# A change to a kernel

A Trainium2 kernel in raw Bass. Each change is traced through the code before it is run; then its result is given, and at the end why.

## The inputs

From the reference program:

~~~python
D_MODEL = 1024
BATCH = 1
SEQ = 512
DEPTH = 1
CTX_LEN = 256
GRID_W = 64
CONV_DIM = D_MODEL
CONV_K = 31
SSM_EXPAND = 2
SSM_INNER = SSM_EXPAND * D_MODEL
SSM_HEAD_DIM = 64
SSM_HEADS = SSM_INNER // SSM_HEAD_DIM
SSM_GROUPS = 8
SSM_HPG = SSM_HEADS // SSM_GROUPS
SSM_STATE = 128
SSM_CONV_K = 5
SSM_CHUNK = 128
SSM_GN = SSM_GROUPS * SSM_STATE
XBC_DIM = SSM_INNER + 2 * SSM_GN
D_FF = 4 * D_MODEL
N_BRANCH = 2
COL_XBC = 0
COL_DT = COL_XBC + XBC_DIM
COL_Z = COL_DT + 2 * SSM_HEADS
COL_GLU = COL_Z + SSM_INNER
COL_GATE = COL_GLU + 2 * CONV_DIM
PROJ_DIM = COL_GATE + N_BRANCH * D_MODEL
EPS = 1e-6
F32 = jnp.float32
_first_inputs = first_inputs
_narrow_inputs = first_inputs
HEAD_DIM = 64
RWKV_HEADS = 8
RWKV_WIDTH = RWKV_HEADS * HEAD_DIM
ATT_Q_HEADS = 8
ATT_KV_HEADS = 2
ATT_GROUP = ATT_Q_HEADS // ATT_KV_HEADS
ATT_WIDTH = ATT_Q_HEADS * HEAD_DIM
KV_WIDTH = ATT_KV_HEADS * HEAD_DIM
WINDOW = 128
BLOCK = 128
DECAY_LORA = 32
ICLR_LORA = 32
GATE_LORA = 96
def setup_inputs(seed=0):
    out = dict(first_inputs(seed))
    for name, value in second_inputs(seed + 1).items():
        if name != "x":
            out[name + "_2"] = value
    for name, value in third_inputs(seed + 2).items():
        if name != "x":
            out[name + "_3"] = value
    return out
def setup_inputs(seed=0):
    import zlib
    import numpy as np
    out = dict(_drawn_inputs(seed))
    spreads = {}
    factors = {'ssm_d': 8.0,
     'gm_ln_g_3': 25.981,
     'gm_ln_b_3': 28.152,
     'gm_b_s_3': 26.518,
     'fox_b_f_3': 48.616,
     'final_norm_g_3': 21.494,
     'ffn_norm_g_3': 3.256,
     'fox_w_o_3': 13.679,
     'ffn_conv_b_3': 3.16,
     'fox_w_qkvf_3': 4.993}
    for name, (base, spread) in spreads.items():
        noise = np.random.default_rng([zlib.crc32(name.encode()), seed]).standard_normal(out[name].shape)
        drawn = base * np.exp(spread * noise) if base else spread * noise
        out[name] = __import__('jax').numpy.asarray(drawn.astype(out[name].dtype))
    for name, factor in factors.items():
        out[name] = (out[name] * factor).astype(out[name].dtype)
    return out
~~~

## The kernel

This version passes the check below. Parts that the changes do not touch are left out, as marked.

~~~python
import math
from contextlib import ExitStack, contextmanager
# ... lines 3 to 8 stand in the diff
P = 128
D = 1024
DB = D // P
T = 512
TC = 256
EPS = 1e-6
RING = 4
SLOT = 2048
class Order:
    def __init__(self, eng, sem):
        self.eng, self.sem, self.n = eng, sem, 0
        self.at = None
# ... lines 21 to 24 left out
    def wait(self, mark):
        if self.at is None:
            self.eng.wait_ge(self.sem, mark)
        else:
            i, base, per = self.at
            self.eng.wait_ge(self.sem, i * per + mark)
    def then(self, ins):
        self.wait(self.tick(ins))
    @contextmanager
    def loop(self, iters, per):
        base = self.n
        with self.eng.Fori(0, iters) as i:
            self.at = (i, base, per)
            yield i
            assert self.n - base == per, (self.n - base, per)
        self.at = None
        self.n = base + per * iters
# ... lines 42 to 49 stand in the diff
        self.sems.append(self.nc.alloc_semaphore(f"{self.name}_{name}"))
        return self.sems[-1]
    def close(self):
        self.nc.clear_and_free_semaphores(self.sems)
        self.nc.all_engine_barrier()
        self.ctx.close()
class Job:
    def __init__(self, w, rhs, kb, cols, parts=1, by="act", m=P, ready=None, tokens=False):
        self.tokens = tokens
        self.ready = ready
        self.w, self.rhs, self.kb, self.cols, self.parts, self.by, self.m = w, rhs, kb, cols, parts, by, m
        self.steps = w.shape[1] // cols * parts
        self.nb = 1 if tokens else max(1, cols // P)
        self.units = self.nb * len(rhs)
        assert kb * cols <= SLOT and kb * P * parts == w.shape[0] and RING % parts == 0
        self.full, self.rest = divmod(self.steps, RING)
    def blocks(self, s):
        return s // self.parts * self.units
class Stream:
    def __init__(self, st, jobs, act_banks, dve_banks):
        self.st, self.jobs = st, jobs
        self.ring = [st.sb(f"weights{s}", [P, SLOT]) for s in range(RING)]
        self.landed = [st.sem(f"weights_landed{s}") for s in range(RING)]
        self.products = st.sem("products_done")
        self.banks = {"act": act_banks, "dve": dve_banks}
        self.emptied = {"act": st.sem("banks_emptied_by_scalar"), "dve": st.sem("banks_emptied_by_vector")}
        step = unit = 0
        done = {"act": 0, "dve": 0}
# ... lines 78 to 84 left out
    def _fill(self, sp, j, s, i, free_at):
        if free_at is not None:
            sp.wait_ge(self.products, free_at)
        group = i * (RING // j.parts) + s // j.parts
        part = s % j.parts
        src = j.w.rearrange("(k p) n -> p k n", p=P)[:, part * j.kb:(part + 1) * j.kb, bass.ds(group * j.cols, j.cols)]
        slot = (j.step0 + s) % RING
        dst = self.ring[slot][:, 0:j.kb * j.cols].rearrange("p (k n) -> p k n", k=j.kb)
        sp.dma_start(dst, src).then_inc(self.landed[slot], 16)
# ... lines 94 to 97 left out
    def load(self, sp, j):
        self.load_first(sp, j)
        self.load_rest(sp, j)
# ... lines 101 to 108 left out
    def _step(self, pe, j, s, i):
        g = j.step0 + s
        slot = g % RING
        pe.wait_ge(self.landed[slot], i * 16 + (g // RING + 1) * 16)
        w = self.ring[slot][:, 0:j.kb * j.cols].rearrange("p (k n) -> p k n", k=j.kb)
        part = s % j.parts
        banks, emptied = self.banks[j.by], self.emptied[j.by]
# ... lines 116 to 132 left out
    def multiply(self, pe, j):
        assert j.full <= 1 or j.blocks(RING) % len(self.banks[j.by]) == 0
        if j.full > 1:
            with pe.Fori(0, j.full) as i:
                for s in range(RING):
                    self._step(pe, j, s, i)
        elif j.full:
            for s in range(RING):
                self._step(pe, j, s, 0)
        for s in range(j.rest):
            self._step_rest(pe, j, s)
    def _step_rest(self, pe, j, s):
        self._step(pe, j, s, j.full)
    def open_banks(self, eng, by):
        eng.sem_inc(self.emptied[by], len(self.banks[by]))
    def _empty(self, eng, j, s, i, take):
        if s % j.parts != j.parts - 1:
            return
        for b in range(j.nb):
            for q in range(len(j.rhs)):
                u = j.blocks(s) + b * len(j.rhs) + q
                banks = self.banks[j.by]
                eng.wait_ge(self.products, i * (RING * j.units) + (j.unit0 + s * j.units + b * len(j.rhs) + q + 1))
                bank = banks[(j.block0 + u) % len(banks)][0:j.m, 0:j.cols if j.tokens else j.rhs[q](0).shape[-1]]
                n = i * (RING // j.parts * j.nb) + (s // j.parts * j.nb + b)
                take(bank, n, q, i, u).then_inc(self.emptied[j.by], 1)
    def empty(self, eng, j, take, order=None, per=0):
        if j.full > 1:
            with (order.loop(j.full, per) if order and per else eng.Fori(0, j.full)) as i:
                for s in range(RING):
                    self._empty(eng, j, s, i, take)
        elif j.full:
            for s in range(RING):
                self._empty(eng, j, s, 0, take)
        for s in range(j.rest):
            self._empty(eng, j, s, j.full, take)
    def wait_emptied(self, eng, j, n=None, extra=0):
        total = j.steps // j.parts * j.units
        k = (total if n is None else n)
        eng.wait_ge(self.emptied[j.by], k + (len(self.banks[j.by]) + j.block0))
class Norm:
    def __init__(self, st, core, name, src, n, bank, work):
        self.core, self.src, self.n, self.bank = core, src, n, bank
        self.squares_buf, self.rms, self.rstd = work
        self.squared, self.summed, self.rooted = (st.sem(f"{name}_{what}") for what in ("squared", "summed", "rooted"))
    @staticmethod
    def work(st):
        return [st.sb(f"squares{k}", [P, T]) for k in range(2)], st.sb("rms", [P, T]), st.sb("rstd", [P, T])
    def squares(self, act, wait):
        for k in range(self.n):
# ... lines 183 to 185 left out
            act.activation(self.squares_buf[k % 2][:], self.src(k), ACT.Square).then_inc(self.squared, 1)
# ... lines 187 to 189 left out
            pe.matmul(self.bank[:, :], self.core.mean_of_width[:], self.squares_buf[k % 2][:],
                      start=k == 0, stop=k == self.n - 1).then_inc(self.summed, 1)
    def root(self, act, eps):
        act.wait_ge(self.summed, self.n)
        act.activation(self.rms[:], self.bank[:, :], ACT.Sqrt, scale=DB / self.n, bias=eps).then_inc(self.rooted, 1)
# ... lines 195 to 200 stand in the diff
    def add(self, name, *pieces):
        n = pieces[0][1].shape[0]
        self.first[name] = self.rows
        for col, ap in pieces:
            done = 0
            while done < n:
                row = self.rows + done
                k = min(n - done, P - row % P)
                self.loads.append((row // P, row % P, k, col, ap[done:done + k, :]))
                done += k
# ... lines 211 to 216 left out
class Core:
    pass
def allocate_core(nc, ctx, ins):
    core = Core()
    core.nc, core.ins = nc, ins
    sb = lambda name, shape: ctx.enter_context(nc.sbuf_tensor(name, shape, F32))
    core.ident = sb("ident", [P, P])
    core.mean_of_width = sb("mean_of_width", [P, P])
    core.mean_of_head = sb("mean_of_head", [P, P])
    core.eps = sb("eps", [P, 1])
    core.resid = sb("resid", [P, DB, T])
# ... lines 228 to 255 left out
    core.columns = sb("columns", [P, par.tiles * P])
    core.mod = sb("mod", [P, 6 * DB, 2])
    core.cond = sb("cond", [P, DB, 2])
    return core
def column(core, name, k=0, n=1):
    first = core.par.first[name]
    if isinstance(k, int):
        return core.columns[:, first + k:first + k + n]
    return core.columns[:, bass.ds(k + first, n)]
def setup_stage(core, x, ctx_in, normed, tok):
    nc, par, ins = core.nc, core.par, core.ins
    st = Stage(nc, "setup")
    raw = st.sb("raw_params", [P, par.tiles, P])
# ... lines 269 to 274 left out
    banks = st.banks(8)
    zeroed, constants, params_in = st.sem("zeroed"), st.sem("constants"), st.sem("params_in")
    tok_in = [st.sem(f"tokens_in{k}") for k in range(2)]
    v_order, a_order = st.sem("vector_order"), st.sem("scalar_order")
# ... lines 279 to 282 left out
    stream = Stream(st, [ada], banks[0:2], banks[2:3])
# ... lines 284 to 288 left out
        def _(sp):
            stream.load_first(sp, ada)
            sp.dma_start(tok[:, 0:4, :], x.rearrange("(b p) d -> p b d", p=P)).then_inc(tok_in[0], 16)
            sp.dma_start(tok[:, 4:6, :], ctx_in.rearrange("(b p) d -> p b d", p=P)).then_inc(tok_in[1], 16)
            stream.load_rest(sp, ada)
# ... lines 294 to 355 left out
            def keep(bank, n, q, i, u):
                return act.activation(core.mod[:, bass.ds(n, 1), :] if not isinstance(n, int) else core.mod[:, n, :],
                                      bank, ACT.Copy)
# ... lines 359 to 391 left out
BB = SSM_GROUPS
# ... lines 393 to 397 left out
COL_GATE = COL_GLU + 2 * D
CONV_K, SHORT_K = 31, 5
SEG = 64
NSEG = T // SEG
PAD, SPAD = CONV_K // 2, SHORT_K // 2
def at(buf, n):
    return buf[:, n:n + 1, :] if isinstance(n, int) else buf[:, bass.ds(n, 1), :]
def projection_stage(core, normed, u, u_dram, xs, bc, bc_dram, cxb, cxb_dram, dt, dta):
    nc, w_in = core.nc, core.ins["w_in"][0]
    st = Stage(nc, "proj")
# ... lines 408 to 416 left out
    RAW = 2
# ... lines 418 to 422 left out
    banks = st.banks(8)
    latents = lambda k: normed[:, k, 0:T]
    context = lambda k: normed[:, k, T:T + TC]
    def steps(w, rhs, by="act"):
        return [Job(w[:, c:c + 256], rhs, DB, 256, by=by) for c in range(0, w.shape[1], 256)]
# ... lines 428 to 436 left out
    stream = Stream(st, [*mixed(glu_b), *mixed(glu_a[s] for s in GLU_ORDER), xj, *mixed(bj), dtj, *mixed(cj)], banks[0:4], banks[4:6])
    padded, conv_done = st.sem("padded"), st.sem("long_conv_order")
    v_conv_done = st.sem("long_conv_of_vector")
    raw_free_l, raw_free_c = st.sem("raw_latents_free"), st.sem("raw_context_free")
    v_order, a_order = st.sem("vector_order"), st.sem("scalar_order")
# ... lines 442 to 464 left out
        def _(pe):
            for j in stream.jobs:
                stream.multiply(pe, j)
# ... lines 468 to 500 left out
                def take(bank, n, q, i, s):
                    act.wait_ge((raw_free_l, raw_free_c)[q], n + (first + 1))
                    raw = (raw_l, raw_c)[q][s // pieces % RAW]
                    return act.activation(raw[:, SPAD:SPAD + bank.shape[-1]], bank, ACT.Copy)
# ... lines 505 to 602 left out
def ssd_stage(core, cum_dram, xs, bc_dram, cxb_dram, dt, dta, normed, ssm_gate):
    nc, w_in = core.nc, core.ins["w_in"][0]
    st = Stage(nc, "ssd")
    H, G, R, N = SSM_HEADS, SSM_GROUPS, SSM_HPG, SSM_N
    W = R * SSM_P
    GB = W // P
    sb = st.sb
# ... lines 610 to 629 left out
    w_z, w_gate = sb("w_z", [P, DB, W]), sb("w_gate", [P, DB, P])
# ... lines 631 to 634 left out
    ones, after, before = mix[:, 4, 0, :], mix[:, 4, 1, :], mix[:, 4, 2, :]
    dta_tm = mix[:, 5, 0:3, :].rearrange("p c (x h) -> p (c x) h", h=2 * H)
    cum_t = mix[0:H, 0:2, :, :].rearrange("h d c t -> h d (c t)")
    banks = st.banks(8)
# ... lines 639 to 655 left out
    v_order, p_order = st.sem("vector_order"), st.sem("pool_order")
# ... lines 657 to 919 left out
def merge_stage(core, normed, ssm_gate, u_dram, y):
    nc, ins = core.nc, core.ins
    st = Stage(nc, "merge")
    resid, mod = core.resid, core.mod
    hidden = st.sb("mlp_hidden", [P, 4 * DB, T])
    conv_gate, merged, u = (hidden[:, k * DB:(k + 1) * DB, :] for k in range(3))
    normed = normed[:, :, 0:T]
    mean = st.sb("mean", [P, T])
    scale2 = st.sb("scale2", [P, DB])
    work = Norm.work(st)
    banks = st.banks(8)
# ... lines 931 to 935 left out
    h_scaled, h_ready, finished = st.sem("h_scaled"), st.sem("h_ready"), st.sem("finished")
    v_order = st.sem("vector_order")
    w_in = ins["w_in"][0]
    def after(sem, per=1):
        return lambda eng, k: eng.wait_ge(sem, (k + 1) * per)
    gate = [Job(w_in[:, c:c + D // 2], [lambda k: normed[:, k, :]], DB, 256, by="act") for c in (COL_GATE, COL_GATE + D // 2)]
# ... lines 942 to 946 left out
    stream = Stream(st, [*gate, conv_out, ssm_out, out, mlp1, mlp2], banks[0:4], banks[4:6])
# ... lines 948 to 951 left out
    with nc.Block() as block:
        @block.sync
        def _(sp):
            sp.dma_start(u, u_dram).then_inc(u_in, 16)
            for j in stream.jobs:
                stream.load(sp, j)
# ... lines 958 to 997 left out
        def _(dve):
# ... lines 999 to 1011 left out
            for k in range(DB):
                dve.scalar_tensor_tensor(u[:, k, :], u[:, k, :], column(core, "conv_ln_w", k), work[2][:], ALU.mult, ALU.mult).then_inc(u_scaled, 1)
            stream.wait_emptied(dve, gate[1])
# ... lines 1015 to 1030 left out
            for k in range(DB):
                dve.scalar_tensor_tensor(normed[:, k, :], resid[:, k, :], scale2[:, k:k + 1], work[2][:], ALU.mult, ALU.mult).then_inc(h_scaled, 1)
# ... lines 1033 to 1039 left out
            for k in range(DB):
                dve.scalar_tensor_tensor(resid[:, k, :], resid[:, k, :], column(core, "final_norm_w", k), work[2][:], ALU.mult, ALU.mult).then_inc(finished, 1)
    st.close()
def first_block(core, scratch):
    nc, ins = core.nc, core.ins
    with ExitStack() as ctx:
        sb = lambda name, shape, stack=ctx: stack.enter_context(nc.sbuf_tensor(name, shape, F32))
        xs, normed, ssm_gate = sb("ssm_x", [P, XB, T]), sb("normed_tokens", [P, DB, T + TC]), sb("ssm_gate", [P, DB, T])
        with ExitStack() as inner:
            dt, dta = (sb(f"ssm_{n}", [2 * SSM_HEADS, T + TC], inner) for n in ("dt", "dt_a"))
            with ExitStack() as proj:
# ... lines 1051 to 1053 left out
                setup_stage(core, ins["x"][0], ins["ctx"][0], normed, tokens)
# ... lines 1055 to 1058 left out
F2B = F2 // P
# ... lines 1060 to 1066 left out
COL_ATT = COL_XG + LORA_G
KVW = 128
COL_GATE2 = COL_ATT + RW + 2 * KVW
GN_EPS = 64e-5
QH, KVH, NEG = 8, 2, -1e30
# ... lines 1072 to 1126 stand in the diff
                for k in range(DB):
                    dve.scalar_tensor_tensor(resid[:, k, :], resid[:, k, :], column(core, final_w, k), work[2][:], ALU.mult, ALU.mult).then_inc(finished, 1)
    st.close()
def each(sem, base=0):
    return lambda eng, k: eng.wait_ge(sem, base + k + 1)
def mix_stage(core, shifted, lora, att, gates_dram, r7, masks):
    nc, ins = core.nc, core.ins
    st = Stage(nc, "mix")
    resid, w_in = core.resid, ins["w_in_2"][0]
    normed = st.sb("normed", [P, DB, T])
    work = Norm.work(st)
# ... lines 1138 to 1143 left out
    banks = st.banks(8)
    small = banks[5:8]
    normed_ready, v_order, a_order, p_order = (st.sem(n) for n in ("normed_ready", "vector_order", "scalar_order", "pool_order"))
# ... lines 1147 to 1152 left out
    ready = lambda pe, k: pe.wait_ge(normed_ready, k + 1)
# ... lines 1154 to 1158 left out
    gate = Job(w_in[:, COL_GATE2:COL_GATE2 + 2 * D], rhs, DB, 256, by="act")
    stream = Stream(st, narrow + [rkv, attj, gate], banks[0:4], [])
    norm = Norm(st, core, "norm", lambda k: resid[:, k, :], DB, banks[4], work)
# ... lines 1162 to 1166 left out
    with nc.Block() as block:
        @block.sync
        def _(sp):
            for w, n in zip(lora_w, ("rwkv_w_lora_up_2", "rwkv_a_lora_up_2", "rwkv_g_lora_up_2")):
                sp.dma_start(w[:], ins[n][0]).then_inc(lora_in, 16)
            for j in stream.jobs:
                stream.load(sp, j)
# ... lines 1174 to 1222 left out
        def _(act):
# ... lines 1224 to 1236 left out
            for q, out, bias in ((0, lw, "rwkv_w0_2"), (1, a, "rwkv_a0_2"), (2, g, None)):
                for b in range(RWB):
                    act.wait_ge(small_done, q * RWB + b + 1)
                    src = small_bank(q * RWB + b)[:, :]
# ... lines 1241 to 1327 left out
    same, full = [place[:, 0, n * P:(n + 1) * P] for n in range(2)], place[:, 0, 2 * P:3 * P]
# ... lines 1329 to 1334 left out
    order.then(pool.affine_select(out=window[:, :, P:2 * P], in_=window[:, :, P:2 * P], compare_op=ALU.is_ge, fill=NEG,
                                  base=0, pattern=[[0, CH], [-1, P]], channel_multiplier=1))
    order.then(pool.affine_select(out=full, in_=full, compare_op=ALU.is_ge, fill=0.0, base=0, pattern=[[1, P]], channel_multiplier=-1))
# ... lines 1338 to 1344 left out
        now, before = same[(n + 1) % 2], same[n % 2]
        order.then(pool.memset(now, 1.0))
        grid = now.rearrange("p (b t) -> p b t", t=m)
        order.then(pool.affine_select(out=grid, in_=grid, compare_op=ALU.is_ge, fill=0.0, base=0, pattern=[[-m, P // m], [0, m]], channel_multiplier=1))
        order.then(pool.affine_select(out=grid, in_=grid, compare_op=ALU.is_ge, fill=0.0, base=m - 1, pattern=[[m, P // m], [0, m]], channel_multiplier=-1))
# ... lines 1350 to 1355 left out
    nc, ins = core.nc, core.ins
    st = Stage(nc, "branch")
    sb = st.sb
# ... lines 1359 to 1385 left out
    banks = st.banks(8)
    w1_bank, t_bank, spare = banks[0:2], banks[2:4], banks[4]
    score_bank, pt_bank, o_bank = banks[5], banks[6], banks[7]
    sem = st.sem
    v_order, p_order = sem("vector_order"), sem("pool_order")
# ... lines 1391 to 1412 left out
        def _(sp):
            sp.dma_start(sinks[:], ins["attn_sinks_2"].to_broadcast([P, QH])).then_inc(sinks_in, 16)
# ... lines 1415 to 1491 left out
                def fill(n):
                    if 4 <= n < 7:
                        pe.wait_ge(token_major, i * 3 + (n - 3))
                    elif n >= 7:
                        pe.wait_ge(masked, i * NP + (n - 6))
                    return fill_bank(n)
# ... lines 1498 to 1695 left out
    nc, ins = core.nc, core.ins
    st = Stage(nc, "join")
    resid = core.resid
# ... lines 1699 to 1702 left out
    banks = st.banks(8)
    gn_bank = banks[6:8]
    gates_in, v_order, made = st.sem("gates_in"), st.sem("vector_order"), st.sem("eps_made")
# ... lines 1706 to 1710 left out
    stream = Stream(st, [attn, rwkv, out], banks[0:4], banks[4:6])
    with nc.Block() as block:
        @block.sync
        def _(sp):
            stream.load(sp, attn)
            sp.dma_start(gates[:], gates_dram).then_inc(gates_in, 16)
            for j in stream.jobs[1:]:
                stream.load(sp, j)
        @block.gpsimd
        def _(pool):
            pool.memset(eps[:], GN_EPS).then_inc(made, 1)
# ... lines 1722 to 1737 left out
        def _(act):
            for b in range(RWB):
                act.wait_ge(centered, b + 1)
                act.activation(sq[:, b, :], y[:, b, :], ACT.Square).then_inc(squared, 1)
            act.wait_ge(made, 1)
            for b in range(RWB):
                act.wait_ge(var, b + 1)
                act.activation(sq[:, b, :], gn_bank[b % 2][:, :], ACT.Sqrt, bias=eps[:]).then_inc(rooted, 1)
            stream.open_banks(act, "act")
            stream.empty(act, attn, lambda bank, n, q, i, s: act.activation(merged[:, n, :], bank, ACT.Copy))
# ... lines 1748 to 1772 left out
def second_block(core, gates_dram):
    nc, ins = core.nc, core.ins
    swiglu_stage(core, "swiglu1", "ffn1_norm_2", ins["ffn1_w_gate_2"][0], ins["ffn1_w_up_2"][0], ins["ffn1_w_down_2"][0])
    with ExitStack() as ctx:
        sb = lambda name, shape: ctx.enter_context(nc.sbuf_tensor(name, shape, F32))
        y, y_att = sb("log_decay_then_y", [P, RWB, T]), sb("exp_minus_then_attention", [P, RWB, T])
        bonus, g = sb("rwkv_bonus", [P, RWB, T]), sb("rwkv_gate", [P, RWB, T])
        with ExitStack() as inner:
# ... lines 1781 to 1788 left out
            with nc.sbuf_tensor("lora", [P, 3, T + 1], F32) as lora:
# ... lines 1790 to 1798 left out
FB3 = F3 // P
FH = 16
NEG3 = -1e30
def normed_residual(dve, order, norm, core, normed, weight, ready, first=0):
    norm.inverse(dve, order)
    for k in range(DB):
        dve.scalar_tensor_tensor(normed[:, k, :], core.resid[:, k, :], column(core, weight, first + k), norm.rstd[:],
                                 ALU.mult, ALU.mult).then_inc(ready, 1)
def gating_stage(core):
    nc, ins = core.nc, core.ins
    st = Stage(nc, "gating")
    sb, sem = st.sb, st.sem
    resid = core.resid
    normed = sb("normed", [P, DB, T])
# ... lines 1813 to 1818 left out
    STEPS = E3 // 256
    part = sb("partial_sums", [P, CH, STEPS])
    mean, var, rstd, eps = sb("mean", [P, CH]), sb("variance", [P, CH]), sb("v_rstd", [P, CH]), sb("ln_eps", [P, 1])
    work = Norm.work(st)
    banks = st.banks(8)
    normed_ready, v_order, a_order = sem("normed_ready"), sem("vector_order"), sem("scalar_order")
# ... lines 1825 to 1832 left out
    stream = Stream(st, [vj, uj, out], banks[0:4], banks[4:6])
    norm = Norm(st, core, "norm", lambda k: resid[:, k, :], DB, banks[6], work)
    s_banks = banks[6:8]
    with nc.Block() as block:
        @block.sync
        def _(sp):
            sp.dma_start(w_s[:], ins["gm_w_s_3"][0].rearrange("g t s -> t g s")).then_inc(w_in_sem, 16)
            stream.load(sp, vj)
            sp.dma_start(ln_g[:], ins["gm_ln_g_3"].to_broadcast([P, E3])).then_inc(small_in, 16)
            sp.dma_start(ln_b[:], ins["gm_ln_b_3"].to_broadcast([P, E3])).then_inc(small_in, 16)
            sp.dma_start(b_s[:].rearrange("p g t -> p (g t)"), ins["gm_b_s_3"].rearrange("l g t -> l (g t)").to_broadcast([P, GROUPS3 * P])).then_inc(small_in, 16)
            stream.load(sp, uj)
            stream.load(sp, out)
        @block.gpsimd
        def _(pool):
            pool.memset(eps[:], LN_EPS).then_inc(masked, 1)
            pool.wait_ge(w_in_sem, 16)
            pool.affine_select(out=w_s[:], in_=w_s[:], compare_op=ALU.is_ge, fill=0.0, base=0, pattern=[[0, GROUPS3], [-1, P]],
                               channel_multiplier=1).then_inc(masked, 1)
# ... lines 1852 to 1871 left out
        def _(act):
# ... lines 1873 to 1878 left out
            for half in range(2):
                act.wait_ge(w_turned, half + 1)
                act.activation(w_t[:, 4 * half:4 * half + 4, :], banks[7][:, :].rearrange("p (g t) -> p g t", g=4), ACT.Copy).then_inc(w_taken, 1)
# ... lines 1882 to 1885 left out
        def _(dve):
# ... lines 1887 to 1892 left out
            for c in range(CH):
                dve.tensor_scalar(v[:, c, :], v[:, c, :], mean[:, c:c + 1], None, ALU.subtract).then_inc(mean_ready, 1)
# ... lines 1895 to 1915 left out
                dve.tensor_tensor(u[:, n, :], u[:, n, :], s_sum, ALU.mult).then_inc(us_ready, 1)
            stream.empty(dve, out, lambda bank, n, q, i, s: dve.tensor_tensor(at(resid, n), bank.unsqueeze(1), at(resid, n), ALU.add))
    st.close()
def conv_ffn_stage(core, layer):
    nc, ins = core.nc, core.ins
# ... lines 1921 to 1991 stand in the diff
    st = Stage(nc, "fox")
    sb, sem = st.sb, st.sem
    resid, w = core.resid, ins["fox_w_qkvf_3"][0]
    DH = D // FH
    normed = sb("normed", [P, DB, T])
# ... lines 1997 to 2010 left out
    work = Norm.work(st)
    banks = st.banks(8)
    normed_ready, v_order, made = sem("normed_ready"), sem("vector_order"), sem("constants")
# ... lines 2014 to 2020 left out
    fj = Job(w[:, 3 * D:3 * D + FH], rhs, DB, FH, by="act", m=FH, ready=lambda pe, kb: pe.wait_ge(normed_ready, kb + 1))
# ... lines 2022 to 2024 left out
    out = Job(ins["fox_w_o_3"][0], [lambda kb: o_t[:, kb, :]], DB, 256, by="dve", ready=lambda pe, kb: pe.wait_ge(o_taken, kb + 1))
    stream = Stream(st, [fj, qj, kj, vj, out], banks[0:4], banks[4:6])
    norm = Norm(st, core, "norm", lambda kb: resid[:, kb, :], DB, banks[6], work)
# ... lines 2028 to 2033 left out
        def _(sp):
            for j in (fj, qj):
                stream.load(sp, j)
            sp.wait_ge(cum_ready, 1)
            sp.dma_start(cum_dram, cum[:]).then_inc(cum_out, 16)
            stream.load(sp, kj)
            sp.wait_ge(cum_out, 16)
            sp.dma_start(cum_k[:].rearrange("p h t -> p (h t)"), cum_dram.rearrange("(o h) t -> o (h t)", o=1).to_broadcast([P, FH * T])).then_inc(spread, 16)
            for j in (vj, out):
                stream.load(sp, j)
# ... lines 2044 to 2189 left out
    st = Stage(nc, "finish")
    resid = core.resid
    normed = st.sb("normed", [P, DB, T])
    out = st.sb("out", [P, CH, D])
    work = Norm.work(st)
    banks = st.banks(5)
    normed_ready, v_order, turned, taken, sent = (st.sem(n) for n in ("normed_ready", "vector_order", "turned", "taken", "sent"))
    norm = Norm(st, core, "norm", lambda k: resid[:, k, :], DB, banks[4], work)
    with nc.Block() as block:
        @block.sync
        def _(sp):
            for c in range(CH):
                sp.wait_ge(taken, 2 * (c + 1))
                sp.dma_start(result[c * P:(c + 1) * P, :], out[:, c, :]).then_inc(sent, 16)
            sp.wait_ge(sent, 16 * CH)
# ... lines 2205 to 2217 left out
        def _(act):
            norm.squares(act, lambda eng, k: None)
            norm.root(act, core.eps[:])
            for n in range(2 * CH):
                c, half = divmod(n, 2)
                act.wait_ge(turned, n + 1)
                act.activation(out[:, c, half * T:(half + 1) * T], banks[n % 4][:, :], ACT.Copy).then_inc(taken, 1)
        @block.vector
        def _(dve):
            order = Order(dve, v_order)
            normed_residual(dve, order, norm, core, normed, "final_norm_g_3", normed_ready)
# ... lines 2229 to 2242 left out
        core = allocate_core(nc, ctx, ins)
# ... lines 2244 to 2251 left out
    arrays, ins = {}, {}
# ... lines 2253 to 2255 left out
        ins[name] = nc.dram_tensor(f"in_{name}", array.shape, mybir.dt.from_np(array.dtype), kind="ExternalInput").ap()
# ... lines 2257 to 2260 left out
~~~

## The check

Each version is built for the chip and then run in the instruction-level simulator with its race detector on. The run must end, and the outputs must be finite and agree with the reference within bounds. A version can fail by a data race, a semaphore race, a deadlock, NaN or inf, wrong values, a read of memory that it has not written, or a refusal by the build. The simulator fills memory that was never written with NaN and refuses most reads of bytes that still belong to an earlier tile.

## Change 1, to the kernel above

~~~diff
--- before.py
+++ after.py
@@ -3,6 +3,7 @@
 import concourse.bass as bass
 from concourse import mybir
 F32 = mybir.dt.float32
+F32R = mybir.dt.float32r
 ALU = mybir.AluOpType
 ACT = mybir.ActivationFunctionType
 AX = mybir.AxisListType
@@ -42,8 +43,12 @@
 class Stage:
     def __init__(self, nc, name):
         self.nc, self.name, self.ctx, self.sems = nc, name, ExitStack(), []
-    def sb(self, name, shape):
-        return self.ctx.enter_context(self.nc.sbuf_tensor(f"{self.name}_{name}", shape, F32))
+    def sb(self, name, shape, dtype=F32):
+        return self.ctx.enter_context(self.nc.sbuf_tensor(f"{self.name}_{name}", shape, dtype))
+    def sb_twice(self, name, shape):
+        with self.nc.sbuf_tensor(f"{self.name}_{name}", shape, F32) as whole:
+            pass
+        return whole, self.sb(f"{name}_low", shape, F32R)
     def banks(self, n):
         return [self.ctx.enter_context(self.nc.psum_tensor(f"{self.name}_bank{k}", [P, 512], F32)) for k in range(n)]
     def sem(self, name):
@@ -195,6 +200,119 @@
     def inverse(self, dve, order):
         dve.wait_ge(self.rooted, 1)
         order.then(dve.reciprocal(self.rstd[:], self.rms[:]))
+class SplitStream:
+    STEP, AHEAD = 2, 2
+    def __init__(self, st, jobs, act_banks, dve_banks):
+        self.jobs = jobs
+        self.ring, self.low = zip(*(st.sb_twice(f"weights{s}", [P, SLOT]) for s in range(RING)))
+        self.high = [st.sb(f"weights_high{s}", [P, SLOT], F32R) for s in range(self.AHEAD)]
+        self.landed = [st.sem(f"weights_landed{s}") for s in range(RING)]
+        self.products, self.high_done, self.low_done = st.sem("products_done"), st.sem("weights_high"), st.sem("weights_low")
+        self.banks = {"act": act_banks, "dve": dve_banks}
+        self.emptied = {"act": st.sem("banks_emptied_by_scalar"), "dve": st.sem("banks_emptied_by_vector")}
+        self.total, done = 0, {"act": 0, "dve": 0}
+        for j in jobs:
+            j.step0, j.block0 = self.total, done[j.by]
+            self.total += j.steps
+            done[j.by] += j.steps // j.parts * j.units
+            assert self.STEP % j.units == 0 and len(j.rhs) == 1
+    def steps(self, eng, j, body, order=None, per=0):
+        full = j.full - (j is self.jobs[-1])
+        if full > 1:
+            with (order.loop(full, per) if order and per else eng.Fori(0, full)) as i:
+                for s in range(RING):
+                    body(i, s)
+        for n in range(0 if full == 1 else full * RING, j.steps):
+            body(n // RING, n % RING)
+    def _step(self, j, i, s, ahead=0):
+        g = j.step0 + s + ahead
+        if isinstance(i, int) and i * RING + g >= self.total:
+            return None
+        return g
+    def load(self, sp):
+        for j in self.jobs:
+            def fill(i, s, j=j):
+                g = self._step(j, i, s)
+                if not isinstance(i, int) or i * RING + g >= RING:
+                    sp.wait_ge(self.products, i * (RING * self.STEP) + (g - RING + 1) * self.STEP)
+                group, part = i * (RING // j.parts) + s // j.parts, s % j.parts
+                src = j.w.rearrange("(k p) n -> p k n", p=P)[:, part * j.kb:(part + 1) * j.kb, bass.ds(group * j.cols, j.cols)]
+                dst = self.ring[g % RING][:, 0:j.kb * j.cols].rearrange("p (k n) -> p k n", k=j.kb)
+                sp.dma_start(dst, src).then_inc(self.landed[g % RING], 16)
+            if j is self.jobs[0]:
+                for s in range(RING):
+                    fill(0, s)
+                with sp.Fori(1, j.full) as i:
+                    for s in range(RING):
+                        fill(i, s)
+                for s in range(j.rest):
+                    fill(j.full, s)
+            else:
+                self.steps(sp, j, fill)
+    def split_high(self, act, j, i, s, ahead=None):
+        ahead = self.AHEAD if ahead is None else ahead
+        g = self._step(j, i, s, ahead)
+        if g is None:
+            return
+        act.wait_ge(self.landed[g % RING], i * 16 + (g // RING + 1) * 16)
+        if not isinstance(i, int) or i * RING + g >= self.AHEAD:
+            act.wait_ge(self.products, i * (RING * self.STEP) + (g - self.AHEAD + 1) * self.STEP)
+        act.activation(self.high[g % self.AHEAD][:], self.ring[g % RING][:], ACT.Copy).then_inc(self.high_done, 1)
+    def split_low(self, dve, j, i, s, ahead=None):
+        ahead = self.AHEAD if ahead is None else ahead
+        g = self._step(j, i, s, ahead)
+        if g is None:
+            return
+        dve.wait_ge(self.high_done, i * RING + (g + 1))
+        dve.tensor_tensor(self.low[g % RING][:], self.ring[g % RING][:], self.high[g % self.AHEAD][:].bitcast(F32), ALU.subtract).then_inc(self.low_done, 1)
+    def multiply(self, pe, j):
+        def body(i, s):
+            g = self._step(j, i, s)
+            pe.wait_ge(self.low_done, i * RING + (g + 1))
+            parts = [b[:, 0:j.kb * j.cols].rearrange("p (k n) -> p k n", k=j.kb) for b in (self.high[g % self.AHEAD], self.low[g % RING])]
+            w_high, w_low = parts
+            part = s % j.parts
+            banks = self.banks[j.by]
+            for b in range(j.nb):
+                n = j.block0 + j.blocks(s) + b
+                if part == 0:
+                    pe.wait_ge(self.emptied[j.by], i * j.blocks(RING) + (n + 1))
+                out = banks[n % len(banks)]
+                for k in range(j.kb):
+                    if j.ready and isinstance(i, int) and i == 0 and s < j.parts and b == 0:
+                        j.ready(pe, part * j.kb + k)
+                    x_high, x_low = j.rhs[0](part * j.kb + k)
+                    first, last = part == 0 and k == 0, part == j.parts - 1 and k == j.kb - 1
+                    cols = slice(b * P, b * P + P)
+                    pe.matmul(out[:, :], w_high[:, k, cols], x_low, start=first, stop=False)
+                    pe.matmul(out[:, :], w_low[:, k, cols], x_high, start=False, stop=False)
+                    ins = pe.matmul(out[:, :], w_high[:, k, cols], x_high, start=False, stop=last)
+                ins.then_inc(self.products, self.STEP // j.units)
+        if j.ready:
+            for s in range(RING):
+                body(0, s)
+            full = j.full - (j is self.jobs[-1])
+            if full > 1:
+                with pe.Fori(1, full) as i:
+                    for s in range(RING):
+                        body(i, s)
+            for n in range(max(full, 1) * RING, j.steps):
+                body(n // RING, n % RING)
+        else:
+            self.steps(pe, j, body)
+    def open_banks(self, eng, by):
+        eng.sem_inc(self.emptied[by], len(self.banks[by]))
+    def empty(self, eng, j, i, s, take):
+        if s % j.parts != j.parts - 1:
+            return
+        for b in range(j.nb):
+            u = j.blocks(s) + b
+            eng.wait_ge(self.products, i * (RING * self.STEP) + ((j.step0 + s) * self.STEP + (b + 1) * self.STEP // j.units))
+            banks = self.banks[j.by]
+            n = i * (RING // j.parts * j.nb) + (s // j.parts * j.nb + b)
+            take(banks[(j.block0 + u) % len(banks)][:, :], n, i, u).then_inc(self.emptied[j.by], 1)
+    def wait_emptied(self, eng, j, n=None):
+        eng.wait_ge(self.emptied[j.by], (j.steps // j.parts * j.units if n is None else n) + (len(self.banks[j.by]) + j.block0))
 class Params:
     def __init__(self):
         self.rows, self.first, self.loads = 0, {}, []
@@ -1072,55 +1190,96 @@
 LEVELS = (2, 4, 8, 16, 32)
 NH = RW // HEAD
 GB2 = 2 * DB
+class SplitOperand:
+    def __init__(self, st, name, blocks):
+        self.whole, self.low = st.sb_twice(name, [P, blocks, T])
+        self.high = st.sb(f"{name}_high", [P, blocks, T], F32R)
+        self.high_done, self.low_done = st.sem(f"{name}_high"), st.sem(f"{name}_low")
+    def round(self, act, n):
+        act.activation(at(self.high, n), at(self.whole, n), ACT.Copy).then_inc(self.high_done, 1)
+    def rest(self, eng, n):
+        eng.wait_ge(self.high_done, n + 1)
+        eng.tensor_tensor(at(self.low, n), at(self.whole, n), at(self.high, n).bitcast(F32), ALU.subtract).then_inc(self.low_done, 1)
+    def parts(self, k):
+        return self.high[:, k, :], self.low[:, k, :]
+    def ready(self, pe, k):
+        pe.wait_ge(self.low_done, k + 1)
 def swiglu_stage(core, name, norm_w, w_gate, w_up, w_down, final_w=None):
     nc = core.nc
     st = Stage(nc, name)
     resid = core.resid
-    normed = st.sb("normed", [P, DB, T])
-    hidden = st.sb("hidden", [P, F2B, T])
+    normed, hidden = SplitOperand(st, "normed", DB), SplitOperand(st, "hidden", F2B)
     work = Norm.work(st)
     banks = st.banks(8)
-    normed_ready, finished, v_order = st.sem("normed_ready"), st.sem("finished"), st.sem("vector_order")
-    gate = Job(w_gate, [lambda k: normed[:, k, :]], DB, 256, by="act", ready=lambda pe, k: pe.wait_ge(normed_ready, k + 1))
-    up = Job(w_up, [lambda k: normed[:, k, :]], DB, 256, by="dve")
-    down = Job(w_down, [lambda k: hidden[:, k, :]], F2B // 2, P, parts=2, by="dve")
-    stream = Stream(st, [gate, up, down], banks[0:4], banks[4:6])
+    normed_whole, finished, v_order = st.sem("normed_whole"), st.sem("finished"), st.sem("vector_order")
+    gate = Job(w_gate, [normed.parts], DB, 256, by="act", ready=normed.ready)
+    up = Job(w_up, [normed.parts], DB, 256, by="dve")
+    down = Job(w_down, [hidden.parts], F2B // 2, P, parts=2, by="dve", ready=hidden.ready)
+    stream = SplitStream(st, [gate, up, down], banks[0:4], banks[4:6])
     norm = Norm(st, core, "norm", lambda k: resid[:, k, :], DB, banks[6], work)
     final = Norm(st, core, "final", lambda k: resid[:, k, :], DB, banks[6], work)
     with nc.Block() as block:
         @block.sync
         def _(sp):
-            for j in stream.jobs:
-                stream.load(sp, j)
+            stream.load(sp)
+        @block.gpsimd
+        def _(pool):
+            for k in range(DB):
+                normed.rest(pool, k)
         @block.tensor
         def _(pe):
             norm.sums(pe)
-            stream.multiply(pe, gate)
-            stream.multiply(pe, up)
-            stream.wait_emptied(pe, up)
-            stream.multiply(pe, down)
+            for j in stream.jobs:
+                stream.multiply(pe, j)
             if final_w:
                 final.sums(pe)
         @block.scalar
         def _(act):
             norm.squares(act, lambda eng, k: None)
+            stream.split_high(act, gate, 0, 0, ahead=0)
             norm.root(act, core.eps[:])
             stream.open_banks(act, "act")
-            stream.empty(act, gate, lambda bank, n, q, i, s: act.activation(at(hidden, n), bank.unsqueeze(1), ACT.Silu))
+            stream.split_high(act, gate, 0, 1, ahead=0)
+            for k in range(DB):
+                act.wait_ge(normed_whole, k + 1)
+                normed.round(act, k)
+            def gate_step(i, s):
+                stream.empty(act, gate, i, s, lambda bank, n, i, u: act.activation(at(hidden.whole, n), bank.unsqueeze(1), ACT.Silu))
+                stream.split_high(act, gate, i, s)
+            def up_step(i, s):
+                stream.split_high(act, up, i, s)
+                for b in range(up.nb):
+                    n = i * (RING * up.nb) + (s * up.nb + b)
+                    stream.wait_emptied(act, up, n + 1)
+                    hidden.round(act, n)
+            stream.steps(act, gate, gate_step)
+            stream.steps(act, up, up_step)
+            stream.steps(act, down, lambda i, s: stream.split_high(act, down, i, s))
             if final_w:
                 final.squares(act, lambda eng, k: stream.wait_emptied(eng, down, k + 1))
                 final.root(act, core.eps[:])
         @block.vector
         def _(dve):
             order = Order(dve, v_order)
+            stream.split_low(dve, gate, 0, 0, ahead=0)
             norm.inverse(dve, order)
             for k in range(DB):
-                dve.scalar_tensor_tensor(normed[:, k, :], resid[:, k, :], column(core, norm_w, k), work[2][:], ALU.mult, ALU.mult).then_inc(normed_ready, 1)
+                dve.scalar_tensor_tensor(normed.whole[:, k, :], resid[:, k, :], column(core, norm_w, k), work[2][:], ALU.mult, ALU.mult).then_inc(normed_whole, 1)
+            stream.split_low(dve, gate, 0, 1, ahead=0)
             stream.open_banks(dve, "dve")
+            stream.steps(dve, gate, lambda i, s: stream.split_low(dve, gate, i, s))
             stream.wait_emptied(dve, gate)
-            stream.empty(dve, up, lambda bank, n, q, i, s: dve.tensor_tensor(at(hidden, n), bank.unsqueeze(1), at(hidden, n), ALU.mult))
-            stream.empty(dve, down, lambda bank, n, q, i, s: dve.scalar_tensor_tensor(
-                at(resid, n), bank.unsqueeze(1), 0.5, at(resid, n), ALU.mult, ALU.add))
+            def up_step(i, s):
+                stream.empty(dve, up, i, s, lambda bank, n, i, u: dve.tensor_tensor(at(hidden.whole, n), bank.unsqueeze(1), at(hidden.whole, n), ALU.mult))
+                stream.split_low(dve, up, i, s)
+                for b in range(up.nb):
+                    hidden.rest(dve, i * (RING * up.nb) + (s * up.nb + b))
+            def down_step(i, s):
+                stream.empty(dve, down, i, s, lambda bank, n, i, u: dve.scalar_tensor_tensor(
+                    at(resid, n), bank.unsqueeze(1), 0.5, at(resid, n), ALU.mult, ALU.add))
+                stream.split_low(dve, down, i, s)
+            stream.steps(dve, up, up_step)
+            stream.steps(dve, down, down_step)
             if final_w:
                 final.inverse(dve, order)
                 stream.wait_emptied(dve, down)
@@ -1921,71 +2080,98 @@
     st = Stage(nc, f"conv_ffn{layer}")
     sb, sem = st.sb, st.sem
     resid = core.resid
-    normed = sb("normed", [P, DB, T])
-    hidden = sb("hidden", [P, FB3, T])
+    normed, hidden = SplitOperand(st, "normed", DB), SplitOperand(st, "hidden", FB3)
     RAW, TAPS = 4, 3
     raw = [sb(f"gate_raw{n}", [P, 1, T + TAPS - 1]) for n in range(RAW)]
     work = Norm.work(st)
     banks = st.banks(8)
-    normed_ready, v_order, padded = sem("normed_ready"), sem("vector_order"), sem("padded")
+    normed_whole, v_order, padded = sem("normed_whole"), sem("vector_order"), sem("padded")
     raw_free, conv_done, silu_done = sem("raw_free"), sem("conv_done"), sem("silu_done")
-    rhs = [lambda k: normed[:, k, :]]
-    gate = Job(ins["ffn_w_gate_3"][layer], rhs, DB, 256, by="act", ready=lambda pe, k: pe.wait_ge(normed_ready, k + 1))
-    up = Job(ins["ffn_w_up_3"][layer], rhs, DB, 256, by="dve")
-    down = Job(ins["ffn_w_down_3"][layer], [lambda k: hidden[:, k, :]], FB3, P, by="dve")
-    stream = Stream(st, [gate, up, down], banks[0:4], banks[4:6])
+    gate = Job(ins["ffn_w_gate_3"][layer], [normed.parts], DB, 256, by="act", ready=normed.ready)
+    up = Job(ins["ffn_w_up_3"][layer], [normed.parts], DB, 256, by="dve")
+    down = Job(ins["ffn_w_down_3"][layer], [hidden.parts], FB3, P, by="dve", ready=hidden.ready)
+    stream = SplitStream(st, [gate, up, down], banks[0:4], banks[4:6])
     norm = Norm(st, core, "norm", lambda k: resid[:, k, :], DB, banks[6], work)
+    block_of = lambda j, i, s, b: i * (RING * j.nb) + (s * j.nb + b)
     with nc.Block() as block:
         @block.sync
         def _(sp):
-            for j in stream.jobs:
-                stream.load(sp, j)
+            stream.load(sp)
         @block.gpsimd
         def _(pool):
             for b in raw:
                 pool.memset(b[:, :, 0:TAPS - 1], 0.0).then_inc(padded, 1)
+            for k in range(DB):
+                normed.rest(pool, k)
         @block.tensor
         def _(pe):
             norm.sums(pe)
-            stream.multiply(pe, gate)
-            stream.multiply(pe, up)
-            stream.wait_emptied(pe, up)
-            stream.multiply(pe, down)
+            for j in stream.jobs:
+                stream.multiply(pe, j)
         @block.scalar
         def _(act):
             norm.squares(act, lambda eng, k: None)
+            stream.split_high(act, gate, 0, 0, ahead=0)
             norm.root(act, core.eps[:])
             stream.open_banks(act, "act")
-            def keep(bank, n, q, i, s):
+            stream.split_high(act, gate, 0, 1, ahead=0)
+            for k in range(DB):
+                act.wait_ge(normed_whole, k + 1)
+                normed.round(act, k)
+            def keep(bank, n, i, u):
                 act.wait_ge(raw_free, n + 1)
-                return act.activation(raw[s % RAW][:, :, TAPS - 1:], bank.unsqueeze(1), ACT.Copy)
-            stream.empty(act, gate, keep)
-            for n in range(FB3):
-                act.wait_ge(conv_done, n + 1)
-                act.activation(hidden[:, n, :], hidden[:, n, :], ACT.Silu).then_inc(silu_done, 1)
+                return act.activation(raw[u % RAW][:, :, TAPS - 1:], bank.unsqueeze(1), ACT.Copy)
+            def gate_step(i, s):
+                stream.empty(act, gate, i, s, keep)
+                stream.split_high(act, gate, i, s)
+            def up_step(i, s):
+                blocks = [block_of(up, i, s, b) for b in range(up.nb)]
+                for n in blocks:
+                    act.wait_ge(conv_done, n + 1)
+                    act.activation(at(hidden.whole, n), at(hidden.whole, n), ACT.Silu).then_inc(silu_done, 1)
+                stream.split_high(act, up, i, s)
+                for n in blocks:
+                    stream.wait_emptied(act, up, n + 1)
+                    hidden.round(act, n)
+            stream.steps(act, gate, gate_step)
+            stream.steps(act, up, up_step)
+            stream.steps(act, down, lambda i, s: stream.split_high(act, down, i, s))
         @block.vector
         def _(dve):
             order = Order(dve, v_order)
-            normed_residual(dve, order, norm, core, normed, "ffn_norm_g_3", normed_ready, layer * DB)
+            stream.split_low(dve, gate, 0, 0, ahead=0)
+            norm.inverse(dve, order)
+            for k in range(DB):
+                dve.scalar_tensor_tensor(normed.whole[:, k, :], resid[:, k, :], column(core, "ffn_norm_g_3", layer * DB + k), work[2][:], ALU.mult, ALU.mult).then_inc(normed_whole, 1)
+            stream.split_low(dve, gate, 0, 1, ahead=0)
             stream.open_banks(dve, "dve")
             dve.sem_inc(raw_free, RAW)
             dve.wait_ge(padded, RAW)
-            per = RING * gate.nb
-            with order.loop(gate.full, per * TAPS) as i:
-                for b in range(per):
-                    n = i * per + b
-                    dve.wait_ge(stream.emptied["act"], i * per + (b + 1 + len(banks[0:4])))
-                    tap = lambda k: raw[b % RAW][:, :, k:k + T]
+            def gate_step(i, s):
+                for b in range(gate.nb):
+                    n = block_of(gate, i, s, b)
+                    stream.wait_emptied(dve, gate, n + 1)
+                    buf = raw[(s * gate.nb + b) % RAW]
                     w = lambda k: column(core, "ffn_conv_w_3", n + (layer * TAPS + k) * FB3)
-                    out = at(hidden, n)
-                    order.then(dve.tensor_scalar(out, tap(0), w(0), column(core, "ffn_conv_b_3", n + layer * FB3), ALU.mult, ALU.add))
-                    order.then(dve.scalar_tensor_tensor(out, tap(1), w(1), out, ALU.mult, ALU.add))
-                    order.then(dve.scalar_tensor_tensor(out, tap(2), w(2), out, ALU.mult, ALU.add))
+                    out = at(hidden.whole, n)
+                    order.then(dve.tensor_scalar(out, buf[:, :, 0:T], w(0), column(core, "ffn_conv_b_3", n + layer * FB3), ALU.mult, ALU.add))
+                    for k in range(1, TAPS):
+                        order.then(dve.scalar_tensor_tensor(out, buf[:, :, k:k + T], w(k), out, ALU.mult, ALU.add))
                     dve.sem_inc(raw_free, 1)
                     dve.sem_inc(conv_done, 1)
-            dve.wait_ge(silu_done, FB3)
-            stream.empty(dve, up, lambda bank, n, q, i, s: dve.tensor_tensor(at(hidden, n), bank.unsqueeze(1), at(hidden, n), ALU.mult))
-            stream.empty(dve, down, lambda bank, n, q, i, s: dve.tensor_tensor(at(resid, n), bank.unsqueeze(1), at(resid, n), ALU.add))
+                stream.split_low(dve, gate, i, s)
+            def up_step(i, s):
+                dve.wait_ge(silu_done, block_of(up, i, s, up.nb))
+                stream.empty(dve, up, i, s, lambda bank, n, i, u: dve.tensor_tensor(at(hidden.whole, n), bank.unsqueeze(1), at(hidden.whole, n), ALU.mult))
+                stream.split_low(dve, up, i, s)
+                for b in range(up.nb):
+                    hidden.rest(dve, block_of(up, i, s, b))
+            def down_step(i, s):
+                stream.empty(dve, down, i, s, lambda bank, n, i, u: dve.tensor_tensor(at(resid, n), bank.unsqueeze(1), at(resid, n), ALU.add))
+                stream.split_low(dve, down, i, s)
+            stream.steps(dve, gate, gate_step, order, RING * gate.nb * TAPS)
+            stream.steps(dve, up, up_step)
+            stream.steps(dve, down, down_step)
     st.close()
 def fox_stage(core, cum_dram):
     nc, ins = core.nc, core.ins
~~~

### Trace

1. The hunks in order.
- H1 adds `F32R`.
- H2 gives `sb` a dtype and adds `sb_twice`: an F32 tensor freed at once, then an F32R tensor of the same shape.
- H3 adds `SplitStream`: `ring`/`low` from `sb_twice`, two `high` buffers, semaphores `landed`, `products`, `high_done`, `low_done`, `emptied`, and new `steps`, `load`, `split_high`, `split_low`, `multiply`, `empty`.
- H4 adds `SplitOperand` and rewrites `swiglu_stage`. `normed` and `hidden` become whole/low/high, GpSimd gains `normed.rest`, and `stream.wait_emptied(pe, up)` is replaced by `ready=hidden.ready`.
- H5 makes the same rewrite in `conv_ffn_stage`, with the convolution moved into `gate_step`.

2. The unrolled tail of `steps`. The line is `for n in range(0 if full == 1 else full * RING, j.steps)`. For `full > 1` the loop covers steps 0 to 4·full−1 and the tail covers the rest. For `full == 1` all steps are unrolled. For `full == 0` the range starts at 0. Each step is visited once.

3. Step counts for `down`.
- In swiglu, `down` has 1024/128·2 = 16 steps, `j.full` = 4 and `full` = 3. The loop runs i = 0..2 and the tail runs n = 12..15. Inside the loop the largest lookahead is step0+8+3+2 = step0+13, below `total` = step0+16. In the tail, n = 14 and 15 give None.
- In conv_ffn, `down` has 8 steps, `j.full` = 2 and `full` = 1, so it is unrolled.
- `multiply` with `ready` does `body(0, s)`, then `Fori(1, 3)`, then `range(12, 16)` in swiglu and `range(4, 8)` in conv_ffn. Coverage matches.

4. The `products` count. With `STEP` = 2, gate and up have `nb` = 2 and add 2//2 = 1 per block. Down has `nb` = 1 and adds 2 per step. Every step therefore adds 2.
- Fill of step G = 4 waits (4−4+1)·2 = 2, so step 0 is multiplied before slot 0 is overwritten.
- `split_high` for G = 2 waits (2−2+1)·2 = 2, so `high[0]` is free.
- `empty` for down at s = 1 waits (step0+1)·2+2, the end of that step's matmuls.
These counts agree.

5. Aliasing of `ring` and `low`. The design needs `low` at the address that `whole` just freed. `fill` waits only on `products`. `split_low` for step G waits only on `high_done` ≥ G+1, which follows `products` ≥ (G−1)·2, so step G−4's read of `low[G % 4]` is finished. The write of `low` follows ACT's read of `ring` through `high_done`. The next DMA into the slot follows the matmuls, which follow `low_done`. The accesses are ordered whether or not the two tensors alias.

6. Names against bytes. `hidden.whole` is written and read as `whole`, then `low` is written by `rest` and read as `low` by PE. For ring slot 0: the DMA writes `ring[0]`, ACT and DVE read `ring[0]`, DVE writes `low[0]`, PE reads `low[0]`, and the next DMA writes `ring[0]` again. In gate and up, `kb * cols` = 8·256 = 2048 = `SLOT`, so the whole slot is rewritten under the name `ring` before each read.

7. The extent of a `down` step. The fill writes `self.ring[g % RING][:, 0:j.kb * j.cols]`. But `split_high` reads `self.ring[g % RING][:]` and `split_low` reads the same, all 2048 columns. Does a down step fill the slot?
- Swiglu has `kb = F2B // 2`, `cols = P`. Conv_ffn has `kb = FB3`, `cols = P`.
- The values of `F2` and `F3` are left out. The assert gives `kb * cols <= 2048`, so F2B ≤ 32 and FB3 ≤ 16.

8. Space bounds F2B. Per partition in `swiglu_stage`:
- `normed`: 2·16 KiB = 32 KiB.
- `hidden`: 2·F2B·2 KiB.
- `ring`: 32 KiB aliased, and `high`: 16 KiB.
- `work`: 8 KiB, and `resid`: 16 KiB.
That is 104 KiB plus 4·F2B KiB, plus `ident`, the two mean matrices, `columns` and the smaller core tensors. The Trainium skill, "SBUF — State Buffer", gives about 208 KiB usable. F2B = 32 needs 232 KiB and cannot fit. F2B must be even and above 16 for `parts=2` to be needed, and at most about 24 to fit. With F2B = 22 the sum is 192 KiB plus the small core tensors, which fits; the exact total cannot be formed. So any build that succeeds has `kb * cols` ≤ 12·128 = 1536 < 2048 in swiglu's `down`.

9. Following that read. Take F2B = 22: gate and up have 11 steps each, and down's step0 = 22, slot 2.
- Slot 2 last held step 18, an up step. DVE then wrote `self.low[2][:]`, all 2048 columns.
- The fill of step 22 writes `ring[2][:, 0:1408]` only.
- At up step 9 of 11 (global 20), `split_high(act, up, i, s)` looks ahead to g = 22 and reads `ring[2][:]`.
- Columns 1408 to 2047 were last written under the name `low[2]`, a different tensor on the same bytes. The read under `ring[2]` meets bytes that still belong to another tile.
This happens on every schedule. The values are finite and PE never uses them, since `multiply` slices `0:j.kb * j.cols`. The fault is the read itself. If the tensors did not alias, the read would be of stale `ring` data, but 32+16+44 KiB more would then exceed SBUF.

10. Earlier candidates in swiglu1: the opening order. ACT does squares, high(0), root, high(1), then the rounds. DVE does low(0), inverse, `normed.whole`, then low(1). High(0) needs only `landed[0]`, and the rounds wait on `normed_whole`. Pool's `rest` waits on `high_done`, which follows `normed_whole`. No cycle forms.

11. The up phase for deadlock. At step s, ACT does high(s+2), which needs PE step s. It then waits for `emptied` of step s's blocks and rounds them. DVE empties s, does low(s+2), then `rest`, which needs those rounds. PE step s+1 needs low(s+1), from the previous trip, and banks emptied at step s. The chain advances. The removed `wait_emptied(pe, up)` is replaced by `ready` at s < `parts`, covering k = 0..F2B−1, each after `low_done`.

12. Same-engine neighbours. DVE's multiply writes `hidden.whole[n]`, and `rest` reads it after `high_done`, which follows `emptied`. `emptied` counts DVE increments in queue order. ACT's Silu write precedes DVE's read through `stream.wait_emptied(dve, gate)`.

13. Operand legality. F32R appears as an output of ACT, DVE and GpSimd, and as both matmul operands. All GpSimd operands are in SBUF. The DMA targets the F32 `ring`, so no cast is asked of the SP queue, which "DMA: Bandwidth & Descriptors" in the Trainium skill restricts to GpSimd. On F32R engine outputs, and on use of a tensor after its context is closed, the Trainium skill does not say. A build refusal stays possible but is not shown by a printed line.

14. Conv_ffn, briefly. `raw[u % RAW]` with u = 2s+b matches `(s * gate.nb + b) % RAW`. `order.loop` ticks 4·2·3 = 24 per trip, equal to `per`. With FB3 = 16 the slot is full, and with less the fault of step 9 repeats, later in the run.

15. Weighing. The semaphore counts close, and no race or cycle was found. A refusal over F32R, the freed handle or space would come first, but it rests on unseen behaviour. The full-slot read `self.ring[g % RING][:]` after a partial fill of a down step is certain once the build passes. It reads bytes last written as `low`. The forecast is a refused read in `swiglu1`, near the end of the up phase.

Verdict before the run: it reads memory that it has not written, or goes out of bounds (chance of passing: 30 in 100).

### Result

The version read memory that it had not written, or went out of bounds.

~~~text
RuntimeError: Attempt to read data for sbuf tensor swiglu1_weights2 (id: 101) accessed memory that's potentially conflicting with
  - swiglu1_weights2_low (line 47, 
~~~

## Trying a fix

Step 9 found it: `swiglu1_weights2` is `ring[2]`, and the conflicting `swiglu1_weights2_low` (line 47, then cut) is `low[2]`. Both splits read `[:]` after a narrower `down` fill. Each split must stop at the extent of the job owning step g, which may be the next job.

~~~diff
--- before.py
+++ after.py
@@ -230,4 +230,9 @@
             return None
         return g
+    def _filled(self, buf, j, i, g):
+        for other in self.jobs:
+            if isinstance(i, int) and other.step0 <= i * RING + g:
+                j = other
+        return buf[:, 0:j.kb * j.cols]
     def load(self, sp):
         for j in self.jobs:
@@ -258,5 +263,6 @@
         if not isinstance(i, int) or i * RING + g >= self.AHEAD:
             act.wait_ge(self.products, i * (RING * self.STEP) + (g - self.AHEAD + 1) * self.STEP)
-        act.activation(self.high[g % self.AHEAD][:], self.ring[g % RING][:], ACT.Copy).then_inc(self.high_done, 1)
+        high, ring = (self._filled(b, j, i, g) for b in (self.high[g % self.AHEAD], self.ring[g % RING]))
+        act.activation(high, ring, ACT.Copy).then_inc(self.high_done, 1)
     def split_low(self, dve, j, i, s, ahead=None):
         ahead = self.AHEAD if ahead is None else ahead
@@ -265,5 +271,6 @@
             return
         dve.wait_ge(self.high_done, i * RING + (g + 1))
-        dve.tensor_tensor(self.low[g % RING][:], self.ring[g % RING][:], self.high[g % self.AHEAD][:].bitcast(F32), ALU.subtract).then_inc(self.low_done, 1)
+        low, ring, high = (self._filled(b, j, i, g) for b in (self.low[g % RING], self.ring[g % RING], self.high[g % self.AHEAD]))
+        dve.tensor_tensor(low, ring, high.bitcast(F32), ALU.subtract).then_inc(self.low_done, 1)
     def multiply(self, pe, j):
         def body(i, s):
~~~

Both splits now touch exactly the columns the fill wrote and PE reads; counts and space stay. With an integer trip the owner is exact. In a register loop the current job's extent is used, which fails only if the last trip looks into a job of another width. F2B = 22 leaves three tail steps, so it does not; F2B = 18 would. The left-out F2 and FB3, and later stages not yet reached, are the remaining risk. Chance of passing: 83 in 100.

The patched version passed the check.

The run confirms that trimming both splits to the owning job's extent passes the check; it was not run on a chip. It does not confirm F2B = 22, a guess at the left-out `F2`. The patch cures the surplus read and gives up no order or overlap. `_filled` leaves one place to mend: with a register `i` it takes the current job, and nothing asserts that a lookahead into the next job keeps that width.

## Why change 1 failed

Most reads under one tensor's name are refused where those bytes were last written under another; the rule comes from the check and the message. Before the change, `Stream._step` read only `0:j.kb * j.cols` and no second tensor shared the ring's bytes.

By the code, only the checker objects: `products`, `landed`, `high_done` and `low_done` order the accesses, and `multiply` leaves the surplus columns unused. The failing version was not run on a chip.

The trace in hindsight. Step 9 decided it, after step 7 set the partial fill against the full-slot read and step 8 bounded the width by space. Those steps hold.

They rested on the left-out `F2`. The value 22 was a guess; its slot 2 agrees with the message, but so would 18. The passing run speaks against 18: there the last register trip of the up job looks ahead to step 18, the first `down` step, and `_filled` would still read all 2048 columns of slot 2. That leaves 22 of these two values, but the left-out `F2` is still not shown. Step 14 rested on the left-out `F3`. The repeat it named in `conv_ffn_stage` exists only if FB3 is below 16, which neither the printed code nor the runs show; `_filled` sits in the shared `SplitStream` and applies there too.

The message settles the aliasing left open in step 5. The build accepted the F32R operands, the freed handle and the space total doubted in steps 8, 13 and 15. F32R behaviour on a chip was not run.

To carry over. When a change puts two tensors on the same SBUF bytes and adds a read of a whole ring slot, compare the read's width with the fill's width for every job in the stream. Include lookahead steps that cross into the next job.
